# A change to a kernel

A Trainium2 kernel in Tile. Each change is traced through the code before it is run; then its result is given, and at the end why.

## The inputs

From the reference program:

~~~python
D_MODEL = 1024
BATCH = 1
SEQ = 2048
DEPTH = 2
MEM_LEN = 256
MIX_W = D_MODEL
GROUP_W = MIX_W // 4
N_FOX_HEADS = 4
N_SB_HEADS = 4
N_MLA_HEADS = 4
N_MEM_HEADS = 4
HEAD_DIM = GROUP_W // 4
MLA_Q_RANK = 256
MLA_KV_RANK = 128
MLA_NOPE = HEAD_DIM
MLA_ROPE = 32
MLA_V = GROUP_W // N_MLA_HEADS
ROPE_THETA = 10000.0
BLOCK_Q = 128
LN_EPS = 1e-5
RMS_EPS = 1e-6
FOX_FORGET_BIAS_INIT = 3.0
DEEPNORM_ALPHA = (2 * DEPTH) ** 0.25
DEEPNORM_BETA = (8 * DEPTH) ** -0.25
SPLIT_SIZES = (GROUP_W, GROUP_W, GROUP_W, N_FOX_HEADS,
               GROUP_W, GROUP_W, GROUP_W,
               MLA_Q_RANK, MLA_KV_RANK, MLA_ROPE,
               GROUP_W,
               MIX_W)
IN_COLS = sum(SPLIT_SIZES)
kernel_name = 'hybrid_fox_stickbreak_mla_memory_deepnorm'
_drawn_inputs = setup_inputs
def setup_inputs(seed: int = 0) -> dict:
    key = jax.random.key(seed)
    ks = jax.random.split(key, 18)
    f32 = jnp.float32
    nrm = lambda k, shape: jax.random.normal(k, shape, f32)
    return {
        'x': nrm(ks[0], (BATCH, SEQ, D_MODEL)),
        'mem': nrm(ks[1], (BATCH, MEM_LEN, D_MODEL)),
        'ln_in_g': 1.0 + 0.02 * nrm(ks[2], (D_MODEL,)),
        'ln_in_b': 0.02 * nrm(ks[3], (D_MODEL,)),
        'mem_ln_g': 1.0 + 0.02 * nrm(ks[4], (D_MODEL,)),
        'mem_ln_b': 0.02 * nrm(ks[5], (D_MODEL,)),
        'w_in': nrm(ks[6], (DEPTH, D_MODEL, IN_COLS)) * D_MODEL ** -0.5,
        'b_forget': FOX_FORGET_BIAS_INIT + 0.1 * nrm(ks[7], (DEPTH, N_FOX_HEADS)),
        'mla_q_norm_g': 1.0 + 0.02 * nrm(ks[8], (DEPTH, MLA_Q_RANK)),
        'w_mla_q_up': nrm(ks[9], (DEPTH, MLA_Q_RANK, N_MLA_HEADS * (MLA_NOPE + MLA_ROPE))) * MLA_Q_RANK ** -0.5,
        'mla_kv_norm_g': 1.0 + 0.02 * nrm(ks[10], (DEPTH, MLA_KV_RANK)),
        'w_mla_kv_up': nrm(ks[11], (DEPTH, MLA_KV_RANK, N_MLA_HEADS * (MLA_NOPE + MLA_V))) * MLA_KV_RANK ** -0.5,
        'w_mem_kv': nrm(ks[12], (DEPTH, D_MODEL, 2 * GROUP_W)) * D_MODEL ** -0.5,
        'w_out': nrm(ks[13], (DEPTH, MIX_W, D_MODEL)) * (MIX_W ** -0.5 * DEEPNORM_BETA),
        'ln_g': 1.0 + 0.02 * nrm(ks[14], (DEPTH, D_MODEL)),
        'ln_b': 0.02 * nrm(ks[15], (DEPTH, D_MODEL)),
    }
def setup_inputs(seed=0):
    import zlib
    import numpy as np
    out = dict(_drawn_inputs(seed))
    spreads = {}
    factors = {'mem': 3.798,
     'ln_in_g': 2.77,
     'ln_in_b': 2.906,
     'mem_ln_g': 8.0,
     'mem_ln_b': 8.0,
     'b_forget': 64.0,
     'mla_q_norm_g': 8.0,
     'w_mla_q_up': 3.846,
     'mla_kv_norm_g': 8.0,
     'w_mla_kv_up': 3.198,
     'w_mem_kv': 3.494}
    for name, (base, spread) in spreads.items():
        noise = np.random.default_rng([zlib.crc32(name.encode()), seed]).standard_normal(out[name].shape)
        drawn = base * np.exp(spread * noise) if base else spread * noise
        out[name] = __import__('jax').numpy.asarray(drawn.astype(out[name].dtype))
    for name, factor in factors.items():
        out[name] = (out[name] * factor).astype(out[name].dtype)
    return out
~~~

## The kernel

This version passes the check below. Parts that the changes do not touch are left out, as marked.

~~~python
import math
from contextlib import ExitStack
import concourse.bass as bass
import concourse.tile as tile
from concourse import bass_isa, mybir
from concourse.masks import make_identity
from concourse._compat import with_exitstack
F16 = mybir.dt.float16
BF16 = mybir.dt.bfloat16
F32 = mybir.dt.float32
I32 = mybir.dt.int32
AF = mybir.ActivationFunctionType
ALU = mybir.AluOpType
AX = mybir.AxisListType
D = 1024
S = 2048
DEPTH = 2
MEM = 256
P = 128
KC = D // P
NT = S // P
NCH = S // 512
LN_EPS = 1e-5
RMS_EPS = 1e-6
ALPHA = (2 * DEPTH) ** 0.25
HEAD_SCALE = 0.125
MLA_SCALE = 96.0 ** -0.5
EXPM = 0x7F800000
NEG = -1.0e38
C_Q = {"fox": 0, "sb": 772, "mem": 1956}
C_K = {"fox": 256, "sb": 1028}
C_V = {"fox": 512, "sb": 1284}
C_F, C_CQ, C_KR, C_G = 768, 1540, 1924, 2212
E20 = 2.0 ** -20
PAIRS = [("sb", 0), ("sb", 1), ("fox", 0), ("fox", 1), ("mla", 0), ("mla", 1), ("mem", 0), ("mem", 1)]
KCOF = {"fox": 0, "sb": 2, "mla": 4, "mem": 6}
@with_exitstack
def hybrid_kernel(ctx: ExitStack, tc: tile.TileContext, x, mem, ln_in_g, ln_in_b, mem_ln_g, mem_ln_b,
# ... lines 39 to 44 left out
    def pool(name, bufs, space=None):
        if space is None:
            return ctx.enter_context(tc.tile_pool(name=name, bufs=bufs))
        return ctx.enter_context(tc.tile_pool(name=name, bufs=bufs, space=space))
    cp = pool("cp", 1)
    hp = pool("hp", NCH)
    kp = pool("kp", 5)
    vp = pool("vp", 5)
    qp = pool("qp", 2)
    qrp = pool("qrp", 1)
    stp = pool("stp", 2)
    rawp = pool("rawp", 2)
    wp = pool("wp", 4)
    ptp = pool("ptp", 8)
    sbp = pool("sbp", 2)
    phl = pool("phl", 2)
    gp = pool("gp", 1)
    op = pool("op", 1)
    bigp = pool("bigp", 2)
    smp = pool("smp", 6)
    scp = pool("scp", 1)
    ps_s = pool("ps_s", 2, bass.MemoryType.PSUM)
    ps_o = pool("ps_o", 2, bass.MemoryType.PSUM)
    ps_p = pool("ps_p", 2, bass.MemoryType.PSUM)
    dr = pool("dr", 1, bass.MemoryType.DRAM)
    V, A, G, T = nc.vector, nc.scalar, nc.gpsimd, nc.tensor
    dma = nc.sync.dma_start
    dmaT = nc.sync.dma_start_transpose
    uid = [0]
    def nm(s):
        uid[0] += 1
        return f"{s}_{uid[0]}"
    id_bf = cp.tile([P, P], BF16, name="id_bf")
    make_identity(nc, id_bf)
    id_f = cp.tile([P, P], F32, name="id_f")
    make_identity(nc, id_f)
    masks = {}
    for kind, base in (("c", 0), ("s", -1)):
        m = cp.tile([P, P], BF16, name="mask_" + kind)
        G.memset(m, 0.0)
        G.affine_select(m, m, pattern=[[-1, P]], compare_op=ALU.is_ge, fill=NEG, base=base, channel_multiplier=1)
        masks[kind] = m
    one = cp.tile([P, 1], F32, name="one")
    V.memset(one, 1.0)
    sc_all = scp.tile([P, 400], F32, name="sc_all")
    sc_at = [0]
    def sc_tile(n=1):
        sc_at[0] += n
        assert sc_at[0] <= 400
        return sc_all[:, sc_at[0] - n:sc_at[0]]
    def pow2(bound, n=1):
        s, u = sc_tile(n), sc_tile(n)
        V.tensor_scalar(bound, bound, 2.0 ** -90, None, op0=ALU.max)
        V.tensor_scalar(s.bitcast(I32), bound.bitcast(I32), EXPM, EXPM, op0=ALU.bitwise_and, op1=ALU.bitwise_xor)
        V.tensor_scalar(u.bitcast(I32), bound.bitcast(I32), EXPM, None, op0=ALU.bitwise_and)
        V.tensor_scalar(s, s, 2.0 ** 13, None, op0=ALU.mult)
        V.tensor_scalar(u, u, 2.0 ** -14, None, op0=ALU.mult)
        return s, u
    def absmax(dst, src):
        V.tensor_reduce(dst, src, axis=AX.X, op=ALU.max, apply_absolute_value=True)
    def allmax(m, n):
        r = smp.tile([P, 8], F32, name=nm("am"), tag="sm")
        G.partition_all_reduce(r[:, :n], m[:, :n], P, bass_isa.ReduceOp.max)
        return r
    def split(hi, lo, src, s, eng=0):
        A.activation(hi, src, AF.Copy, scale=s)
        V.scalar_tensor_tensor(lo, src, s, hi, op0=ALU.mult, op1=ALU.subtract)
    def wprep(srcs, n=P):
        raws, res = [], []
        m = smp.tile([P, 8], F32, name=nm("wm"), tag="sm")
        for j, src in enumerate(srcs):
            r = rawp.tile([P, KC, n], F32, name=nm("raw"), tag="raw")
            dma(r, src.rearrange("(k p) n -> p k n", p=P))
            absmax(m[:, j:j + 1], r.rearrange("p k n -> p (k n)"))
            raws.append(r)
        if len(srcs) > 1:
            V.tensor_reduce(m[:, 7:8], m[:, :len(srcs)], axis=AX.X, op=ALU.max)
            b = allmax(m[:, 7:8], 1)
        else:
            b = allmax(m, 1)
        s, u = pow2(b[:, 0:1])
        for r in raws:
            w = wp.tile([P, 2, KC, n], F16, name=nm("w"), tag="w")
            split(w[:, 0], w[:, 1], r, s)
            res.append(w)
        return res, s, u
    def bound_gb(g, b, f):
        m = smp.tile([P, 8], F32, name=nm("gb"), tag="sm")
        absmax(m[:, 0:1], g)
        if b is None:
            V.tensor_scalar(m[:, 2:3], m[:, 0:1], f, None, op0=ALU.mult)
        else:
            absmax(m[:, 1:2], b)
            V.tensor_scalar(m[:, 2:3], m[:, 0:1], m[:, 1:2], f, op0=ALU.add, op1=ALU.mult)
        return pow2(m[:, 2:3])
    def rsqrt(v, n):
        y = smp.tile([P, 8], F32, name=nm("ry"), tag="sm")[:, :n]
        t = smp.tile([P, 8], F32, name=nm("rt"), tag="sm")[:, :n]
        V.tensor_scalar(y.bitcast(I32), v.bitcast(I32), 1, None, op0=ALU.logical_shift_right)
        V.tensor_scalar(y.bitcast(I32), y.bitcast(I32), -1.0, float(0x5F3759DF), op0=ALU.mult, op1=ALU.add)
        for _ in range(4):
            V.scalar_tensor_tensor(t, y, 0.5, y, op0=ALU.mult, op1=ALU.mult)
            V.tensor_tensor(t, t, v, op=ALU.mult)
            V.scalar_tensor_tensor(y, t, 1.5, y, op0=ALU.subtract, op1=ALU.mult)
        V.tensor_copy(v, y)
    def load_gb(g, b):
        t = bigp.tile([P, 2, D], F32, name=nm("gb"), tag="big")
        dma(t[:, 0], g.partition_broadcast(P))
        dma(t[:, 1], b.partition_broadcast(P))
        return t
    def layer_norm(xt, gb):
        st = smp.tile([P, 2, 6], F32, name=nm("bst"), tag="bst")
        xv = xt.rearrange("p (a f) -> p a f", a=2)
        for a in range(2):
            V.bn_stats(st[:, a], xv[:, a])
        mv = smp.tile([P, 8], F32, name=nm("mv"), tag="sm")
        V.bn_aggr(mv[:, 0:2], st)
        V.tensor_scalar(mv[:, 2:3], mv[:, 1:2], LN_EPS, None, op0=ALU.add)
        rsqrt(mv[:, 2:3], 1)
        V.tensor_scalar(xt, xt, mv[:, 0:1], mv[:, 2:3], op0=ALU.subtract, op1=ALU.mult)
        G.tensor_tensor(xt, xt, gb[:, 0], op=ALU.mult)
        V.tensor_tensor(xt, xt, gb[:, 1], op=ALU.add)
    def to_T(xt, s, dst_hi, dst_lo):
        h = phl.tile([P, 2, D], F16, name=nm("hl"), tag="phl")
        split(h[:, 0], h[:, 1], xt, s)
        dmaT(dst_hi, h[:, 0])
        dmaT(dst_lo, h[:, 1])
    def mm3(ps, lw, rw, first=True, last=True):
        n = len(lw)
        for k in range(n):
            (lh, ll), (rh, rl) = lw[k], rw[k]
            T.matmul(ps, lh, rh, start=(first and k == 0), stop=False)
            T.matmul(ps, lh, rl, start=False, stop=False)
            T.matmul(ps, ll, rh, start=False, stop=(last and k == n - 1))
    def hilo(ps, s, rows=P, n=512):
        t = stp.tile([P, 2, 512], F16, name=nm("hilo"), tag="hilo")
        A.activation(t[:rows, 0, :n], ps, AF.Copy, scale=s)
        V.scalar_tensor_tensor(t[:rows, 1, :n], ps, s, t[:rows, 0, :n], op0=ALU.mult, op1=ALU.subtract)
        return t
    def k_stack(t, dst, n):
        for h in range(2):
            for a in range(2):
                dma(dst[a * 64:(a + 1) * 64, h, :n], t[h * 64:(h + 1) * 64, a, :n])
    def q_stack(t, dst):
        for h in range(2):
            dma(dst[0:64, h], t[h * 64:(h + 1) * 64])
            dma(dst[64:128, h, 0], t[h * 64:(h + 1) * 64, 1])
            dma(dst[64:128, h, 1], t[h * 64:(h + 1) * 64, 0])
    memTd = dr.tile([P, 2, KC, MEM], F16, name="memTd")
    def mem_prologue():
        gb = load_gb(mem_ln_g, mem_ln_b)
        s, u = bound_gb(gb[:, 0], gb[:, 1], 32.0)
        mt = [ptp.tile([P, KC, MEM], F16, name=nm("memT"), tag="pt") for _ in range(2)]
        for t in range(2):
            xt = rawp.tile([P, D], F32, name=nm("mx"), tag="raw")
            dma(xt, mem[t * P:(t + 1) * P])
            layer_norm(xt, gb)
            to_T(xt, s, mt[0][:, :, t * P:(t + 1) * P], mt[1][:, :, t * P:(t + 1) * P])
        for a in range(2):
            dma(memTd[:, a], mt[a])
        return s, u
    def scores(kind, h, i, b, qs, ks, qr, kr):
        n = min(1024, (i + 1) * P - 1024 * b)
        ps = ps_s.tile([P, 1024], F32, name=nm("s"), tag="s")
# ... lines 209 to 224 left out
        return ps, n
    def emit_T(hl, n, pt, j):
        for a in range(2):
            dmaT(pt[a][:, 0:n // P, j, :], hl[:, a, :n])
    def softmax_tile(kind, h, i, j, qs, ks, qr, kr, fb, sc, nsc, pts):
        sm = smp.tile([P, 8], F32, name=nm("sm"), tag="sm")
        sbt = sbp.tile([P, S], F32, name=nm("sb"), tag="sb")
# ... lines 232 to 248 left out
        for b in range(nb):
            n = min(1024, n_all - 1024 * b)
            src = sbt[:, b * 1024:b * 1024 + n]
            hl = phl.tile([P, 2, 1024], F16, name=nm("hl"), tag="phl")
# ... lines 253 to 255 left out
    def stick_tile(h, i, j, qs, ks, sc, nsc, pts):
        nb = i // 8 + 1
        carry = None
        for b in range(nb - 1, -1, -1):
            ps, n = scores("sb", h, i, b, qs, ks, None, None)
            at = sbp.tile([P, 2, 1024], F32, name=nm("sg"), tag="sb")
            A.activation(at[:, 1, :n], ps[:, :n], AF.Sigmoid, scale=nsc)
            A.activation(at[:, 0, :n], ps[:, :n], AF.Sigmoid, scale=sc)
            keep, w = at[:, 1, :n], at[:, 0, :n]
            V.tensor_tensor_scan(keep[:, ::-1], keep[:, ::-1], keep[:, ::-1],
                                 1.0 if carry is None else carry, op0=ALU.mult, op1=ALU.bypass)
            if carry is None:
                V.tensor_scalar(w[:, n - 1:n], w[:, n - 1:n], 2.0 ** 15, None, op0=ALU.mult)
            else:
                V.tensor_scalar(w[:, n - 1:n], w[:, n - 1:n], carry, 2.0 ** 15, op0=ALU.mult, op1=ALU.mult)
            V.scalar_tensor_tensor(w[:, :n - 1], w[:, :n - 1], 2.0 ** 15, keep[:, 1:n], op0=ALU.mult, op1=ALU.mult)
            if b:
                ct = smp.tile([P, 8], F32, name=nm("cy"), tag="sm")
                V.tensor_copy(ct[:, 0:1], keep[:, 0:1])
                carry = ct[:, 0:1]
            hl = phl.tile([P, 2, 1024], F16, name=nm("hl"), tag="phl")
            G.tensor_scalar(hl[:, 0, :n], w, 1.0, 1.0, op0=ALU.mult, op1=ALU.mult)
            V.tensor_tensor(hl[:, 1, :n], w, hl[:, 0, :n], op=ALU.subtract)
            emit_T(hl, n, pts[b], j)
    def gate_out(o_ps, ncol, og, h):
        tmp = op.tile([64, 512], F32, name=nm("ot"), tag="ot")
        A.copy(tmp[:, :ncol], o_ps[64:128, :ncol])
        V.tensor_tensor(og[h * 64:(h + 1) * 64, :ncol], o_ps[0:64, :ncol], tmp[:, :ncol], op=ALU.add)
    def emit_g(og, sg, ncol, dst):
        V.scalar_tensor_tensor(og[:, :ncol], og[:, :ncol], 2.0 ** -30, sg, op0=ALU.mult, op1=ALU.mult)
        gh = op.tile([P, 2, 512], F16, name=nm("gh"), tag="gh")
        A.copy(gh[:, 0, :ncol], og[:, :ncol])
        V.tensor_tensor(gh[:, 1, :ncol], og[:, :ncol], gh[:, 0, :ncol], op=ALU.subtract)
        dma(dst, gh[:, :, :ncol])
    def layer(l, hT, s_h, u_h, s_m, u_m, ah):
        gd = dr.tile([KC, P, 2, S], F16, name=f"gd{l}")
        qd = dr.tile([2, P, 2, S], F16, name=f"qd{l}")
        kd = dr.tile([2, P, 2, S], F16, name=f"kd{l}")
        rd = dr.tile([2, 64, 2, S], F16, name=f"rd{l}")
        vd = dr.tile([2, NCH, P, 4, 2, P], F16, name=f"vd{l}")
        krd = dr.tile([P, NT, P], F16, name=f"krd{l}")
        fd = dr.tile([4, S], F32, name=f"fd{l}")
        U_G = sc_tile(8)
        W = w_in[l]
        info = {}
        def hops(c, kcs=range(KC)):
            return [(hT[c][:, 0, k, :], hT[c][:, 1, k, :]) for k in kcs]
        def htile(c, t):
            return [(hT[c][:, 0, k, t * P:(t + 1) * P], hT[c][:, 1, k, t * P:(t + 1) * P]) for k in range(KC)]
        def wops(w):
            return [(w[:, 0, k], w[:, 1, k]) for k in range(KC)]
        def S_of(s, u, s_x, u_x):
            S_, U_ = sc_tile(), sc_tile()
            V.tensor_scalar(S_, s, s_x, E20, op0=ALU.mult, op1=ALU.mult)
            V.tensor_scalar(U_, u, u_x, 2.0 ** 20, op0=ALU.mult, op1=ALU.mult)
            return S_, U_
        def latent():
            gqk = bigp.tile([P, 3, P], F32, name=nm("gqk"), tag="big")
            dma(gqk[:, 0:2].rearrange("p a b -> p (a b)"), mla_q_norm_g[l].partition_broadcast(P))
            dma(gqk[:, 2], mla_kv_norm_g[l].partition_broadcast(P))
            s_cq, u_cq = bound_gb(gqk[:, 0:2].rearrange("p a b -> p (a b)"), None, 16.0)
            s_ck, u_ck = bound_gb(gqk[:, 2], None, 16.0)
            V.tensor_scalar(gqk[:, 0:2], gqk[:, 0:2], s_cq, None, op0=ALU.mult)
            V.tensor_scalar(gqk[:, 2], gqk[:, 2], s_ck, None, op0=ALU.mult)
            (w1, w2), s1, u1 = wprep([W[:, C_CQ:C_CQ + P], W[:, C_CQ + P:C_CQ + 2 * P]])
            (w3,), s3, u3 = wprep([W[:, C_CQ + 2 * P:C_CQ + 3 * P]])
            rawt = rawp.tile([P, KC, 36], F32, name=nm("raw"), tag="raw")
            dma(rawt[:, :, 0:32], W[:, C_KR:C_KR + 32].rearrange("(k p) n -> p k n", p=P))
            dma(rawt[:, :, 32:36], W[:, C_F:C_F + 4].rearrange("(k p) n -> p k n", p=P))
            m = smp.tile([P, 8], F32, name=nm("wm"), tag="sm")
# ... lines 326 to 328 left out
            wsm = qrp.tile([P, 2, 800], F16, name=nm("wsm"), tag="qr")
# ... lines 330 to 335 left out
            u_f = sc_tile()
            V.tensor_scalar(u_f, u4, u_h, None, op0=ALU.mult)
            rq = rawp.tile([P, 2, 4, 96], F32, name=nm("raw"), tag="raw")
            dma(rq, w_mla_q_up[l].rearrange("(k p) (h d) -> p k h d", p=P, d=96))
            m = smp.tile([P, 8], F32, name=nm("wm"), tag="sm")
            absmax(m[:, 0:1], rq.rearrange("p k h d -> p (k h d)"))
            b = allmax(m, 1)
            s5, u5 = pow2(b[:, 0:1])
            wq = bigp.tile([P, 2, 2, 2, 256], F16, name=nm("wq"), tag="big")
            for k in range(2):
                for p in range(2):
                    for src, dst in (
                        (rq[:, k, 2 * p:2 * p + 2, 0:64], lambda a: wq[:, a, k, p, 0:128].rearrange("q (h d) -> q h d", h=2)),
                        (rq[:, k, 2 * p:2 * p + 2, 64:96], lambda a: wq[:, a, k, p, 128:192].rearrange("q (h d) -> q h d", h=2)),
                        (rq[:, k, 2 * p:2 * p + 2, 80:96], lambda a: wq[:, a, k, p, 192:256].rearrange("q (h d) -> q h d", h=2)[:, :, 0:16]),
                        (rq[:, k, 2 * p:2 * p + 2, 64:80], lambda a: wq[:, a, k, p, 192:256].rearrange("q (h d) -> q h d", h=2)[:, :, 16:32]),
                    ):
                        split(dst(0), dst(1), src, s5)
            rk = rawp.tile([P, 4, 2, 64], F32, name=nm("raw"), tag="raw")
            dma(rk, w_mla_kv_up[l].rearrange("p (h t d) -> p h t d", h=4, t=2))
            m = smp.tile([P, 8], F32, name=nm("wm"), tag="sm")
# ... lines 357 to 365 left out
            V.tensor_tensor(S_c, S_kn, S_kr, op=ALU.min)
            V.tensor_scalar(a_n, S_c, U_kn, E20, op0=ALU.mult, op1=ALU.mult)
            V.tensor_scalar(a_r, S_c, U_kr, E20, op0=ALU.mult, op1=ALU.mult)
            V.tensor_tensor(sc, U_kn, U_kr, op=ALU.max)
            V.tensor_scalar(sc, sc, U_q, MLA_SCALE, op0=ALU.mult, op1=ALU.mult)
            V.tensor_scalar(nsc, sc, -1.0, None, op0=ALU.mult)
            info["mla"] = (sc, nsc)
            info["mla_v"] = U_kn
            f_all = sbp.tile([4, S], F32, name=nm("fall"), tag="sb")
            for c in range(NCH):
                raw = sbp.tile([P, 4, 420], F32, name=nm("craw"), tag="sb")
                ss = smp.tile([P, 8], F32, name=nm("ss"), tag="sm")
                junk = phl.tile([P, 256], F32, name=nm("junk"), tag="phl")
                for t in range(4):
                    ps = ps_p.tile([P, 512], F32, name=nm("pl"), tag="p")
# ... lines 381 to 393 left out
                cT = [ptp.tile([P, 4, 3, P], F16, name=nm("cT"), tag="pt") for _ in range(2)]
                for t in range(4):
# ... lines 396 to 399 left out
                    hl = phl.tile([P, 2, 384], F16, name=nm("chl"), tag="phl")
# ... lines 401 to 404 left out
                kt = phl.tile([P, 4, P], F16, name=nm("krt"), tag="phl")
                x1, x2 = raw[:, :, 384:400], raw[:, :, 400:416]
                cst = op.tile([P, 2, 4, 16], F32, name=nm("cst"), tag="cst")
# ... lines 408 to 410 left out
                rt = stp.tile([P, 4, 4, 16], F32, name=nm("rrt"), tag="hilo")
# ... lines 412 to 422 left out
                krT = phl.tile([P, 4, P], F16, name=nm("krT"), tag="phl")
                dmaT(krT, kt.rearrange("p t d -> p (t d)"))
                dma(krd[:, 4 * c:4 * c + 4], krT)
                pf = ps_p.tile([P, 512], F32, name=nm("pf"), tag="p")
                for t in range(4):
                    T.transpose(pf[0:4, t * P:(t + 1) * P], raw[:, t, 416:420], id_f)
                A.activation(f_all[:, c * 512:(c + 1) * 512], pf[0:4], AF.Copy, scale=u_f[0:4])
                cs = rawp.tile([P, 512], F32, name=nm("cs"), tag="raw")
                dma(cs, cs_d[:, c * 512:(c + 1) * 512])
                def crow(b):
                    return cT[0][:, :, b, :], cT[1][:, :, b, :]
                for p in range(2):
                    ps = ps_p.tile([P, 512], F32, name=nm("pq"), tag="p")
                    mm3(ps, [(wq[:, 0, k, p, 0:128], wq[:, 1, k, p, 0:128]) for k in range(2)], [crow(0), crow(1)])
                    t = hilo(ps, E20)
                    dma(qd[p, :, :, c * 512:(c + 1) * 512], t)
                    ps = ps_p.tile([P, 512], F32, name=nm("pr"), tag="p")
                    mm3(ps, [(wq[:, 0, k, p, 128:256], wq[:, 1, k, p, 128:256]) for k in range(2)], [crow(0), crow(1)])
                    r1 = op.tile([64, 512], F32, name=nm("r1"), tag="og")
                    r2 = op.tile([64, 512], F32, name=nm("r2"), tag="ot")
# ... lines 443 to 447 left out
                    ps = ps_p.tile([P, 512], F32, name=nm("pk"), tag="p")
# ... lines 449 to 451 left out
                    ps = ps_p.tile([P, 512], F32, name=nm("pv"), tag="p")
                    for t4 in range(4):
                        mm3(ps[:, t4 * P:(t4 + 1) * P], [(cT[0][:, t4, 2], cT[1][:, t4, 2])],
                            [tuple(wk[:, a, 1, 2 * p:2 * p + 2].rearrange("q h d -> q (h d)") for a in range(2))])
                    vt = v_evac(ps)
                    dma(vd[p, c], vt)
            bf = scp.tile([4, 1], F32, name=nm("bf"), tag=nm("bf"))
            dma(bf, b_forget[l].rearrange("(h o) -> h o", o=1))
            A.activation(f_all, f_all, AF.Identity, bias=bf)
            t = sbp.tile([4, S], F32, name=nm("ft"), tag="sb")
            A.activation(t, f_all, AF.Abs)
            A.activation(t, t, AF.Exp, scale=-1.0)
            A.activation(t, t, AF.Ln, bias=1.0)
            V.scalar_tensor_tensor(f_all, f_all, 0.0, t, op0=ALU.min, op1=ALU.subtract)
            V.tensor_tensor_scan(f_all, f_all, f_all, 0.0, op0=ALU.add, op1=ALU.bypass)
            dma(fd, f_all)
        def v_evac(ps):
            vt = vp.tile([P, 4, 2, P], F16, name=nm("v"), tag="v")
            src = ps.rearrange("p (a d) -> p a d", d=64)
            dv = vt.rearrange("p t h d -> p (t h) d")
            A.activation(dv[:, :, 0:64], src, AF.Copy, scale=E20)
            V.scalar_tensor_tensor(dv[:, :, 64:128], src, E20, dv[:, :, 0:64], op0=ALU.mult, op1=ALU.subtract)
            return vt
        def pair(kind, p):
            kc = KCOF[kind] + p
            ks, vs = [], []
            (wg,), sgw, ugw = wprep([W[:, C_G + kc * P:C_G + (kc + 1) * P]])
            S_g, U_g = S_of(sgw, ugw, s_h, u_h)
            u_g = sc_tile()
            V.tensor_scalar(u_g, ugw, u_h, None, op0=ALU.mult)
            fb = [None, None]
            kr = None
            if kind == "mla":
                sc, nsc = info["mla"]
                U_v = info["mla_v"]
                kr = bigp.tile([P, NT, P], F16, name=nm("kr"), tag="big")
                dma(kr, krd)
            else:
                (wq,), sq, uq = wprep([W[:, C_Q[kind] + p * P:C_Q[kind] + (p + 1) * P]])
                S_q, U_q = S_of(sq, uq, s_h, u_h)
                if kind == "mem":
                    (wk,), sk, uk = wprep([w_mem_kv[l][:, p * P:(p + 1) * P]])
                    (wv,), sv, uv = wprep([w_mem_kv[l][:, 256 + p * P:256 + (p + 1) * P]])
                    sx, ux = s_m, u_m
                else:
                    (wk,), sk, uk = wprep([W[:, C_K[kind] + p * P:C_K[kind] + (p + 1) * P]])
                    (wv,), sv, uv = wprep([W[:, C_V[kind] + p * P:C_V[kind] + (p + 1) * P]])
                    sx, ux = s_h, u_h
                S_k, U_k = S_of(sk, uk, sx, ux)
                S_v, U_v = S_of(sv, uv, sx, ux)
                sc, nsc = sc_tile(), sc_tile()
                V.tensor_scalar(sc, U_q, U_k, HEAD_SCALE, op0=ALU.mult, op1=ALU.mult)
                V.tensor_scalar(nsc, sc, -1.0, None, op0=ALU.mult)
            V.tensor_scalar(U_G[:, kc:kc + 1], U_v, U_g, 2.0 ** 15, op0=ALU.mult, op1=ALU.mult)
            if kind == "fox":
                isc = sc_tile()
                V.tensor_scalar(isc, S_q, S_k, -8.0, op0=ALU.mult, op1=ALU.mult)
                for h in range(2):
                    f = bigp.tile([P, S], F32, name=nm("fb"), tag="big")
                    dma(f, fd[2 * p + h:2 * p + h + 1, :].partition_broadcast(P))
                    V.tensor_scalar(f, f, isc, None, op0=ALU.mult)
                    fb[h] = f
            if kind == "mem":
                mT = [ptp.tile([P, KC, MEM], F16, name=nm("memT"), tag="pt") for _ in range(2)]
# ... lines 516 to 518 left out
                ps = ps_p.tile([P, 512], F32, name=nm("pk"), tag="p")
                mm3(ps[:, :MEM], wops(wk), mo)
                t = hilo(ps[:, :MEM], E20, n=MEM)
                km = kp.tile([P, 2, 512], F16, name=nm("k"), tag="k")
                k_stack(t, km, MEM)
                vm = vp.tile([P, 4, 2, P], F16, name=nm("v"), tag="v")
                ps = ps_p.tile([P, 512], F32, name=nm("pv"), tag="p")
                for t in range(2):
                    mm3(ps[:, t * P:(t + 1) * P], [(a[:, t * P:(t + 1) * P], b[:, t * P:(t + 1) * P]) for a, b in mo], wops(wv))
                src = ps[:, :256].rearrange("p (a d) -> p a d", d=64)
                dv = vm.rearrange("p t h d -> p (t h) d")[:, 0:4]
                A.activation(dv[:, :, 0:64], src, AF.Copy, scale=E20)
                V.scalar_tensor_tensor(dv[:, :, 64:128], src, E20, dv[:, :, 0:64], op0=ALU.mult, op1=ALU.subtract)
            for c in range(NCH):
                qs = qp.tile([P, 2, 2, 512], F16, name=nm("q"), tag="q")
                qr = None
                if kind == "mla":
                    sl = slice(c * 512, (c + 1) * 512)
                    kst = kp.tile([P, 2, 512], F16, name=nm("k"), tag="k")
                    qr = qrp.tile([P, 2, 512], F16, name=nm("qr"), tag="qr")
# ... lines 539 to 547 left out
                    vt = vp.tile([P, 4, 2, P], F16, name=nm("v"), tag="v")
# ... lines 549 to 551 left out
                else:
                    if kind != "mem":
                        ps = ps_p.tile([P, 512], F32, name=nm("pk"), tag="p")
                        mm3(ps, wops(wk), hops(c))
                        t = hilo(ps, E20)
                        kst = kp.tile([P, 2, 512], F16, name=nm("k"), tag="k")
                        k_stack(t, kst, 512)
                        ks.append(kst)
                    ps = ps_p.tile([P, 512], F32, name=nm("pq"), tag="p")
                    mm3(ps, wops(wq), hops(c))
                    t = hilo(ps, E20)
                    q_stack(t, qs)
                    if kind != "mem":
                        ps = ps_p.tile([P, 512], F32, name=nm("pv"), tag="p")
                        for t in range(4):
                            mm3(ps[:, t * P:(t + 1) * P], htile(c, t), wops(wv))
                        vs.append(v_evac(ps))
                ps = ps_p.tile([P, 512], F32, name=nm("pg"), tag="p")
                mm3(ps, wops(wg), hops(c))
                sgm = stp.tile([P, 512], F32, name=nm("sgm"), tag="hilo")
                A.activation(sgm, ps, AF.Sigmoid, scale=u_g)
                sg = gp.tile([P, 512], F32, name=nm("sg"), tag="sg")
                V.scalar_tensor_tensor(sg, ps, E20, sgm, op0=ALU.mult, op1=ALU.mult)
                if kind == "mem":
                    og = op.tile([P, 512], F32, name=nm("og"), tag="og")
                    for h in range(2):
                        ps = ps_s.tile([P, 1024], F32, name=nm("s"), tag="s")
# ... lines 579 to 583 left out
                        sm = smp.tile([P, 16], F32, name=nm("smm"), tag="smm")
                        V.tensor_reduce(sm[:, 0:4], psv, axis=AX.X, op=ALU.max)
                        V.tensor_scalar(sm[:, 4:8], sm[:, 0:4], nsc, None, op0=ALU.mult)
                        pe = sbp.tile([P, 4, MEM], F32, name=nm("pe"), tag="sb")
# ... lines 588 to 592 left out
                        hl = phl.tile([P, 2, 1024], F16, name=nm("hl"), tag="phl")
                        for j in range(4):
                            G.tensor_scalar(hl[:, 0, j * MEM:(j + 1) * MEM], pe[:, j], sm[:, 12 + j:13 + j], 1.0, op0=ALU.mult, op1=ALU.mult)
                            V.scalar_tensor_tensor(hl[:, 1, j * MEM:(j + 1) * MEM], pe[:, j], sm[:, 12 + j:13 + j],
                                                   hl[:, 0, j * MEM:(j + 1) * MEM], op0=ALU.mult, op1=ALU.subtract)
                        pt = [ptp.tile([P, 4, 2, P], F16, name=nm("pt"), tag="pt") for _ in range(2)]
                        for a in range(2):
                            dmaT(pt[a].rearrange("p j k q -> p (j k) q"), hl[:, a])
                        o = ps_o.tile([P, 512], F32, name=nm("o"), tag="o")
                        for n, (a, k) in enumerate(((0, 0), (1, 0), (1, 1), (0, 1))):
                            m = 64 if a else 128
                            T.matmul(o[0:m], vm[:, k, h, 0:m], pt[a][:, :, k, :], start=(n == 0), stop=(n == 3))
                        gate_out(o, 512, og, h)
                    emit_g(og, sg, 512, gd[kc, :, :, c * 512:(c + 1) * 512])
                    continue
                for g in (2 * c, 2 * c + 1):
                    og = op.tile([P, 512], F32, name=nm("og"), tag="og")
                    nb = (2 * g + 1) // 8 + 1
                    for h in range(2):
                        pts = [[ptp.tile([P, 8, 2, P], F16, name=nm("pt"), tag="pt") for _ in range(2)] for _ in range(nb)]
                        for j in range(2):
                            i = 2 * g + j
                            if kind == "sb":
                                stick_tile(h, i, j, qs, ks, sc, nsc, pts)
                            else:
                                softmax_tile(kind, h, i, j, qs, ks, qr, kr, fb[h], sc, nsc, pts)
                        o = ps_o.tile([P, 512], F32, name=nm("o"), tag="o")
                        nk = 2 * g + 2
                        seq = [(0, 0)] + [(1, k) for k in range(nk)] + [(0, k) for k in range(1, nk)]
                        for n, (a, k) in enumerate(seq):
                            j0 = 0 if k <= 2 * g else 1
                            m = 64 if a else 128
                            T.matmul(o[0:m, j0 * P:256], vs[k // 4][:, k % 4, h, 0:m],
                                     pts[k // 8][a][:, k % 8, j0:, :].rearrange("p j q -> p (j q)"),
                                     start=(n == 0), stop=(n == len(seq) - 1))
                        gate_out(o, 256, og, h)
                    emit_g(og, sg[:, (g % 2) * 256:(g % 2 + 1) * 256], 256, gd[kc, :, :, g * 256:(g + 1) * 256])
        for idx, (kind, p) in enumerate(PAIRS):
            if idx == 1:
                latent()
            pair(kind, p)
        gb = load_gb(ln_g[l], ln_b[l])
        last = l == DEPTH - 1
        if not last:
            s_n, u_n = bound_gb(gb[:, 0], gb[:, 1], 32.0)
        mx = smp.tile([P, 8], F32, name=nm("wm"), tag="sm")
        for k in range(KC):
            r = rawp.tile([P, D], F32, name=nm("raw"), tag="raw")
            dma(r, w_out[l][k * P:(k + 1) * P, :])
            absmax(mx[:, k:k + 1], r)
        V.tensor_tensor(mx, mx, U_G, op=ALU.mult)
        V.tensor_reduce(mx[:, 0:1], mx, axis=AX.X, op=ALU.max)
        b = allmax(mx, 1)
        s_o, u_o = pow2(b[:, 0:1])
        fk = sc_tile(8)
        V.tensor_scalar(fk, U_G, s_o, None, op0=ALU.mult)
        wo = []
        for k in range(KC):
            r = rawp.tile([P, D], F32, name=nm("raw"), tag="raw")
            dma(r, w_out[l][k * P:(k + 1) * P, :])
            w = ptp.tile([P, 2, D], F16, name=nm("wo"), tag="pt")
            split(w[:, 0], w[:, 1], r, fk[:, k:k + 1])
            wo.append(w)
        hTn = None
        ahn = None
        if not last:
            hTn = [None] * NCH
            ahn = dr.tile([S, D], F32, name=f"ah{l + 1}")
        for c2 in range(8):
            gc = sbp.tile([P, KC, 2, 256], F16, name=nm("gc"), tag="sb")
            for a in range(2):
                dma(gc[:, :, a], gd[:, :, a, c2 * 256:(c2 + 1) * 256].rearrange("k p t -> p k t"))
            for t in range(2):
                tt = c2 * 2 + t
                ps = ps_s.tile([P, 1024], F32, name=nm("y"), tag="s")
# ... lines 668 to 673 left out
                yt = rawp.tile([P, D], F32, name=nm("yt"), tag="raw")
# ... lines 675 to 684 left out
    def finish_h(yt, tt, s, hTn, ahn):
        c, j = tt // 4, tt % 4
        if j == 0:
            hTn[c] = hp.tile([P, 2, KC, 512], F16, name=nm("hT"), tag="hT")
        to_T(yt, s, hTn[c][:, 0, :, j * P:(j + 1) * P], hTn[c][:, 1, :, j * P:(j + 1) * P])
        A.mul(yt, yt, ALPHA)
        dma(ahn[tt * P:(tt + 1) * P, :], yt)
    gb = load_gb(ln_in_g, ln_in_b)
    s_h, u_h = bound_gb(gb[:, 0], gb[:, 1], 32.0)
    hT = [None] * NCH
    ah = dr.tile([S, D], F32, name="ah0")
    for tt in range(NT):
        xt = rawp.tile([P, D], F32, name=nm("xt"), tag="raw")
# ... lines 698 to 705 left out
_INS = ['x', 'mem', 'ln_in_g', 'ln_in_b', 'mem_ln_g', 'mem_ln_b', 'w_in', 'b_forget', 'mla_q_norm_g',
        'w_mla_q_up', 'mla_kv_norm_g', 'w_mla_kv_up', 'w_mem_kv', 'w_out', 'ln_g', 'ln_b']
_OUTS = [((1, 2048, 1024), 'float32')]
def _rope_tables():
    import numpy as np
    half = 16
    inv = (10000.0 ** (-np.arange(half) / half)).astype(np.float32)
    ang = np.arange(S, dtype=np.float32)[:, None] * inv[None, :]
    cos = np.cos(ang.astype(np.float64)).astype(np.float32)
    sin = np.sin(ang.astype(np.float64)).astype(np.float32)
    tok = lambda a: np.ascontiguousarray(a.reshape(NT, P, half).transpose(1, 0, 2))
    c2 = np.concatenate([cos, cos], axis=1).T
    s2 = np.concatenate([-sin, sin], axis=1).T
    return tok(cos), tok(sin), np.ascontiguousarray(np.concatenate([c2, c2, s2, s2], axis=0))
def kernel(**inputs):
# ... lines 721 to 729 left out
    for name, a in named:
        arrays[name] = a
        args.append(nc.dram_tensor(name, a.shape, _mybir.dt.from_np(a.dtype), kind="ExternalInput").ap())
    for i, (shape, dtype) in enumerate(_OUTS):
        dt = _mybir.dt.from_np(_np.dtype(dtype))
        args.append(nc.dram_tensor(f"out_{i}_dram", shape, dt, kind="ExternalOutput").ap())
# ... lines 736 to 741 left out
~~~

## The check

Each version is built for the chip and then run in the instruction-level simulator with its race detector on. The run must end, and the outputs must be finite and agree with the reference within bounds. A version can fail by a data race, a semaphore race, a deadlock, NaN or inf, wrong values, a read of memory that it has not written, or a refusal by the build. The simulator fills memory that was never written with NaN and refuses most reads of bytes that still belong to an earlier tile. Tile gives a tile its slot at its first write; tiles of one tag take their slots in the order in which the code first writes them, while other ready work may be reordered; a deadlock over slots is found when the kernel is built.

## Change 1, to the kernel above

~~~diff
--- before.py
+++ after.py
@@ -52,15 +52,14 @@
     vp = pool("vp", 5)
     qp = pool("qp", 2)
     qrp = pool("qrp", 1)
-    stp = pool("stp", 2)
+    stp = pool("stp", 3)
     rawp = pool("rawp", 2)
     wp = pool("wp", 4)
-    ptp = pool("ptp", 8)
-    sbp = pool("sbp", 2)
+    ptp = pool("ptp", 7)
+    sbp = pool("sbp", 4)
     phl = pool("phl", 2)
-    gp = pool("gp", 1)
+    gp = pool("gp", 2)
     op = pool("op", 1)
-    bigp = pool("bigp", 2)
     smp = pool("smp", 6)
     scp = pool("scp", 1)
     ps_s = pool("ps_s", 2, bass.MemoryType.PSUM)
@@ -148,7 +147,7 @@
             V.scalar_tensor_tensor(y, t, 1.5, y, op0=ALU.subtract, op1=ALU.mult)
         V.tensor_copy(v, y)
     def load_gb(g, b):
-        t = bigp.tile([P, 2, D], F32, name=nm("gb"), tag="big")
+        t = sbp.tile([P, 2, D], F32, name=nm("gb"), tag="sb")
         dma(t[:, 0], g.partition_broadcast(P))
         dma(t[:, 1], b.partition_broadcast(P))
         return t
@@ -161,9 +160,8 @@
         V.bn_aggr(mv[:, 0:2], st)
         V.tensor_scalar(mv[:, 2:3], mv[:, 1:2], LN_EPS, None, op0=ALU.add)
         rsqrt(mv[:, 2:3], 1)
-        V.tensor_scalar(xt, xt, mv[:, 0:1], mv[:, 2:3], op0=ALU.subtract, op1=ALU.mult)
-        G.tensor_tensor(xt, xt, gb[:, 0], op=ALU.mult)
-        V.tensor_tensor(xt, xt, gb[:, 1], op=ALU.add)
+        V.scalar_tensor_tensor(xt, xt, mv[:, 0:1], gb[:, 0], op0=ALU.subtract, op1=ALU.mult)
+        V.scalar_tensor_tensor(xt, xt, mv[:, 2:3], gb[:, 1], op0=ALU.mult, op1=ALU.add)
     def to_T(xt, s, dst_hi, dst_lo):
         h = phl.tile([P, 2, D], F16, name=nm("hl"), tag="phl")
         split(h[:, 0], h[:, 1], xt, s)
@@ -264,28 +262,26 @@
             keep, w = at[:, 1, :n], at[:, 0, :n]
             V.tensor_tensor_scan(keep[:, ::-1], keep[:, ::-1], keep[:, ::-1],
                                  1.0 if carry is None else carry, op0=ALU.mult, op1=ALU.bypass)
-            if carry is None:
-                V.tensor_scalar(w[:, n - 1:n], w[:, n - 1:n], 2.0 ** 15, None, op0=ALU.mult)
-            else:
-                V.tensor_scalar(w[:, n - 1:n], w[:, n - 1:n], carry, 2.0 ** 15, op0=ALU.mult, op1=ALU.mult)
-            V.scalar_tensor_tensor(w[:, :n - 1], w[:, :n - 1], 2.0 ** 15, keep[:, 1:n], op0=ALU.mult, op1=ALU.mult)
+            if carry is not None:
+                G.tensor_scalar(w[:, n - 1:n], w[:, n - 1:n], carry, 1.0, op0=ALU.mult, op1=ALU.mult)
+            G.tensor_tensor(w[:, :n - 1], w[:, :n - 1], keep[:, 1:n], op=ALU.mult)
             if b:
                 ct = smp.tile([P, 8], F32, name=nm("cy"), tag="sm")
                 V.tensor_copy(ct[:, 0:1], keep[:, 0:1])
                 carry = ct[:, 0:1]
             hl = phl.tile([P, 2, 1024], F16, name=nm("hl"), tag="phl")
-            G.tensor_scalar(hl[:, 0, :n], w, 1.0, 1.0, op0=ALU.mult, op1=ALU.mult)
-            V.tensor_tensor(hl[:, 1, :n], w, hl[:, 0, :n], op=ALU.subtract)
+            A.activation(hl[:, 0, :n], w, AF.Copy, scale=2.0 ** 15)
+            V.scalar_tensor_tensor(hl[:, 1, :n], w, 2.0 ** 15, hl[:, 0, :n], op0=ALU.mult, op1=ALU.subtract)
             emit_T(hl, n, pts[b], j)
     def gate_out(o_ps, ncol, og, h):
         tmp = op.tile([64, 512], F32, name=nm("ot"), tag="ot")
         A.copy(tmp[:, :ncol], o_ps[64:128, :ncol])
         V.tensor_tensor(og[h * 64:(h + 1) * 64, :ncol], o_ps[0:64, :ncol], tmp[:, :ncol], op=ALU.add)
     def emit_g(og, sg, ncol, dst):
-        V.scalar_tensor_tensor(og[:, :ncol], og[:, :ncol], 2.0 ** -30, sg, op0=ALU.mult, op1=ALU.mult)
+        G.tensor_tensor(og[:, :ncol], og[:, :ncol], sg, op=ALU.mult)
         gh = op.tile([P, 2, 512], F16, name=nm("gh"), tag="gh")
         A.copy(gh[:, 0, :ncol], og[:, :ncol])
-        V.tensor_tensor(gh[:, 1, :ncol], og[:, :ncol], gh[:, 0, :ncol], op=ALU.subtract)
+        G.tensor_tensor(gh[:, 1, :ncol], og[:, :ncol], gh[:, 0, :ncol], op=ALU.subtract)
         dma(dst, gh[:, :, :ncol])
     def layer(l, hT, s_h, u_h, s_m, u_m, ah):
         gd = dr.tile([KC, P, 2, S], F16, name=f"gd{l}")
@@ -295,6 +291,8 @@
         vd = dr.tile([2, NCH, P, 4, 2, P], F16, name=f"vd{l}")
         krd = dr.tile([P, NT, P], F16, name=f"krd{l}")
         fd = dr.tile([4, S], F32, name=f"fd{l}")
+        fld = dr.tile([4, S], F32, name=f"fld{l}")
+        sgd = dr.tile([KC, P, S], F32, name=f"sgd{l}")
         U_G = sc_tile(8)
         W = w_in[l]
         info = {}
@@ -310,7 +308,8 @@
             V.tensor_scalar(U_, u, u_x, 2.0 ** 20, op0=ALU.mult, op1=ALU.mult)
             return S_, U_
         def latent():
-            gqk = bigp.tile([P, 3, P], F32, name=nm("gqk"), tag="big")
+            lat = sbp.tile([P, S], F32, name=nm("lat"), tag="sb")
+            gqk = lat[:, 1024:1024 + 384].rearrange("p (a b) -> p a b", a=3)
             dma(gqk[:, 0:2].rearrange("p a b -> p (a b)"), mla_q_norm_g[l].partition_broadcast(P))
             dma(gqk[:, 2], mla_kv_norm_g[l].partition_broadcast(P))
             s_cq, u_cq = bound_gb(gqk[:, 0:2].rearrange("p a b -> p (a b)"), None, 16.0)
@@ -341,7 +340,7 @@
             absmax(m[:, 0:1], rq.rearrange("p k h d -> p (k h d)"))
             b = allmax(m, 1)
             s5, u5 = pow2(b[:, 0:1])
-            wq = bigp.tile([P, 2, 2, 2, 256], F16, name=nm("wq"), tag="big")
+            wq = lat.bitcast(F16)[:, 0:2048].rearrange("p (a k c n) -> p a k c n", a=2, k=2, c=2)
             for k in range(2):
                 for p in range(2):
                     for src, dst in (
@@ -371,7 +370,6 @@
             V.tensor_scalar(nsc, sc, -1.0, None, op0=ALU.mult)
             info["mla"] = (sc, nsc)
             info["mla_v"] = U_kn
-            f_all = sbp.tile([4, S], F32, name=nm("fall"), tag="sb")
             for c in range(NCH):
                 raw = sbp.tile([P, 4, 420], F32, name=nm("craw"), tag="sb")
                 ss = smp.tile([P, 8], F32, name=nm("ss"), tag="sm")
@@ -426,7 +424,9 @@
                 pf = ps_p.tile([P, 512], F32, name=nm("pf"), tag="p")
                 for t in range(4):
                     T.transpose(pf[0:4, t * P:(t + 1) * P], raw[:, t, 416:420], id_f)
-                A.activation(f_all[:, c * 512:(c + 1) * 512], pf[0:4], AF.Copy, scale=u_f[0:4])
+                fl = stp.tile([4, 512], F32, name=nm("fl"), tag="hilo")
+                A.activation(fl, pf[0:4], AF.Copy, scale=u_f[0:4])
+                dma(fld[:, c * 512:(c + 1) * 512], fl)
                 cs = rawp.tile([P, 512], F32, name=nm("cs"), tag="raw")
                 dma(cs, cs_d[:, c * 512:(c + 1) * 512])
                 def crow(b):
@@ -455,6 +455,16 @@
                             [tuple(wk[:, a, 1, 2 * p:2 * p + 2].rearrange("q h d -> q (h d)") for a in range(2))])
                     vt = v_evac(ps)
                     dma(vd[p, c], vt)
+        def v_evac(ps):
+            vt = vp.tile([P, 4, 2, P], F16, name=nm("v"), tag="v")
+            src = ps.rearrange("p (a d) -> p a d", d=64)
+            dv = vt.rearrange("p t h d -> p (t h) d")
+            A.activation(dv[:, :, 0:64], src, AF.Copy, scale=E20)
+            V.scalar_tensor_tensor(dv[:, :, 64:128], src, E20, dv[:, :, 0:64], op0=ALU.mult, op1=ALU.subtract)
+            return vt
+        def forget():
+            f_all = sbp.tile([4, S], F32, name=nm("fall"), tag="sb")
+            dma(f_all, fld)
             bf = scp.tile([4, 1], F32, name=nm("bf"), tag=nm("bf"))
             dma(bf, b_forget[l].rearrange("(h o) -> h o", o=1))
             A.activation(f_all, f_all, AF.Identity, bias=bf)
@@ -465,26 +475,28 @@
             V.scalar_tensor_tensor(f_all, f_all, 0.0, t, op0=ALU.min, op1=ALU.subtract)
             V.tensor_tensor_scan(f_all, f_all, f_all, 0.0, op0=ALU.add, op1=ALU.bypass)
             dma(fd, f_all)
-        def v_evac(ps):
-            vt = vp.tile([P, 4, 2, P], F16, name=nm("v"), tag="v")
-            src = ps.rearrange("p (a d) -> p a d", d=64)
-            dv = vt.rearrange("p t h d -> p (t h) d")
-            A.activation(dv[:, :, 0:64], src, AF.Copy, scale=E20)
-            V.scalar_tensor_tensor(dv[:, :, 64:128], src, E20, dv[:, :, 0:64], op0=ALU.mult, op1=ALU.subtract)
-            return vt
+        U_g, U_V = [None] * KC, [None] * KC
+        def gate(kc):
+            (wg,), sgw, ugw = wprep([W[:, C_G + kc * P:C_G + (kc + 1) * P]])
+            U_g[kc] = S_of(sgw, ugw, s_h, u_h)[1]
+            u_g = sc_tile()
+            V.tensor_scalar(u_g, ugw, u_h, None, op0=ALU.mult)
+            for c in range(NCH):
+                ps = ps_p.tile([P, 512], F32, name=nm("pg"), tag="p")
+                mm3(ps, wops(wg), hops(c))
+                sgm = stp.tile([P, 512], F32, name=nm("sgm"), tag="hilo")
+                A.activation(sgm, ps, AF.Sigmoid, scale=u_g)
+                V.scalar_tensor_tensor(sgm, ps, 2.0 ** -50, sgm, op0=ALU.mult, op1=ALU.mult)
+                dma(sgd[kc, :, c * 512:(c + 1) * 512], sgm)
         def pair(kind, p):
             kc = KCOF[kind] + p
             ks, vs = [], []
-            (wg,), sgw, ugw = wprep([W[:, C_G + kc * P:C_G + (kc + 1) * P]])
-            S_g, U_g = S_of(sgw, ugw, s_h, u_h)
-            u_g = sc_tile()
-            V.tensor_scalar(u_g, ugw, u_h, None, op0=ALU.mult)
             fb = [None, None]
             kr = None
             if kind == "mla":
                 sc, nsc = info["mla"]
                 U_v = info["mla_v"]
-                kr = bigp.tile([P, NT, P], F16, name=nm("kr"), tag="big")
+                kr = sbp.tile([P, NT, P], F16, name=nm("kr"), tag="sb")
                 dma(kr, krd)
             else:
                 (wq,), sq, uq = wprep([W[:, C_Q[kind] + p * P:C_Q[kind] + (p + 1) * P]])
@@ -502,12 +514,15 @@
                 sc, nsc = sc_tile(), sc_tile()
                 V.tensor_scalar(sc, U_q, U_k, HEAD_SCALE, op0=ALU.mult, op1=ALU.mult)
                 V.tensor_scalar(nsc, sc, -1.0, None, op0=ALU.mult)
-            V.tensor_scalar(U_G[:, kc:kc + 1], U_v, U_g, 2.0 ** 15, op0=ALU.mult, op1=ALU.mult)
+            U_V[kc] = U_v
             if kind == "fox":
                 isc = sc_tile()
                 V.tensor_scalar(isc, S_q, S_k, -8.0, op0=ALU.mult, op1=ALU.mult)
+                if p == 0:
+                    forget()
+                    info["fb"] = [sbp.tile([P, S], F32, name=nm("fb"), tag="sb") for _ in range(2)]
                 for h in range(2):
-                    f = bigp.tile([P, S], F32, name=nm("fb"), tag="big")
+                    f = info["fb"][h]
                     dma(f, fd[2 * p + h:2 * p + h + 1, :].partition_broadcast(P))
                     V.tensor_scalar(f, f, isc, None, op0=ALU.mult)
                     fb[h] = f
@@ -566,12 +581,8 @@
                         for t in range(4):
                             mm3(ps[:, t * P:(t + 1) * P], htile(c, t), wops(wv))
                         vs.append(v_evac(ps))
-                ps = ps_p.tile([P, 512], F32, name=nm("pg"), tag="p")
-                mm3(ps, wops(wg), hops(c))
-                sgm = stp.tile([P, 512], F32, name=nm("sgm"), tag="hilo")
-                A.activation(sgm, ps, AF.Sigmoid, scale=u_g)
                 sg = gp.tile([P, 512], F32, name=nm("sg"), tag="sg")
-                V.scalar_tensor_tensor(sg, ps, E20, sgm, op0=ALU.mult, op1=ALU.mult)
+                dma(sg, sgd[kc, :, c * 512:(c + 1) * 512])
                 if kind == "mem":
                     og = op.tile([P, 512], F32, name=nm("og"), tag="og")
                     for h in range(2):
@@ -600,8 +611,8 @@
                             dmaT(pt[a].rearrange("p j k q -> p (j k) q"), hl[:, a])
                         o = ps_o.tile([P, 512], F32, name=nm("o"), tag="o")
                         for n, (a, k) in enumerate(((0, 0), (1, 0), (1, 1), (0, 1))):
-                            m = 64 if a else 128
-                            T.matmul(o[0:m], vm[:, k, h, 0:m], pt[a][:, :, k, :], start=(n == 0), stop=(n == 3))
+                            r0, r1 = (64 * k, 64 * k + 64) if a else (0, 128)
+                            T.matmul(o[r0:r1], vm[:, k, h, 0:r1 - r0], pt[a][:, :, k, :], start=(n == 0), stop=(n == 3))
                         gate_out(o, 512, og, h)
                     emit_g(og, sg, 512, gd[kc, :, :, c * 512:(c + 1) * 512])
                     continue
@@ -621,16 +632,21 @@
                         seq = [(0, 0)] + [(1, k) for k in range(nk)] + [(0, k) for k in range(1, nk)]
                         for n, (a, k) in enumerate(seq):
                             j0 = 0 if k <= 2 * g else 1
-                            m = 64 if a else 128
-                            T.matmul(o[0:m, j0 * P:256], vs[k // 4][:, k % 4, h, 0:m],
+                            r0, r1 = (64 * (k % 2), 64 * (k % 2) + 64) if a else (0, 128)
+                            T.matmul(o[r0:r1, j0 * P:256], vs[k // 4][:, k % 4, h, 0:r1 - r0],
                                      pts[k // 8][a][:, k % 8, j0:, :].rearrange("p j q -> p (j q)"),
                                      start=(n == 0), stop=(n == len(seq) - 1))
                         gate_out(o, 256, og, h)
                     emit_g(og, sg[:, (g % 2) * 256:(g % 2 + 1) * 256], 256, gd[kc, :, :, g * 256:(g + 1) * 256])
         for idx, (kind, p) in enumerate(PAIRS):
             if idx == 1:
+                for kc in range(KC):
+                    gate(kc)
+            if idx == 2:
                 latent()
             pair(kind, p)
+        for kc in range(KC):
+            V.tensor_scalar(U_G[:, kc:kc + 1], U_V[kc], U_g[kc], 2.0 ** 15, op0=ALU.mult, op1=ALU.mult)
         gb = load_gb(ln_g[l], ln_b[l])
         last = l == DEPTH - 1
         if not last:
@@ -650,7 +666,8 @@
         for k in range(KC):
             r = rawp.tile([P, D], F32, name=nm("raw"), tag="raw")
             dma(r, w_out[l][k * P:(k + 1) * P, :])
-            w = ptp.tile([P, 2, D], F16, name=nm("wo"), tag="pt")
+            w = (ptp.tile([P, 2, D], F16, name=nm("wo"), tag="pt") if k < 6 else
+                 wp.tile([P, 2, D], F16, name=nm("wo"), tag="w"))
             split(w[:, 0], w[:, 1], r, fk[:, k:k + 1])
             wo.append(w)
         hTn = None
~~~

### Trace

1. Hunks in order.
- Pools: `stp` 2→3, `ptp` 8→7, `sbp` 2→4, `gp` 1→2, `bigp` removed.
- `load_gb`: tag "big" becomes "sb".
- `layer_norm`: three operations become two fused ones.
- `stick_tile`: the factor 2^15 moves to the split, and products move to `G`.
- `emit_g`: two operations move to `G`, and 2^-30 is dropped.
- `layer`: new DRAM tiles `fld` and `sgd`.
- `latent`: `gqk` and `wq` become views of `lat`; `f_all` becomes per-chunk `fl`, stored to `fld`.
- `v_evac` moves; `forget` and `gate` are new.
- `pair`: gate weights removed, `kr` and `fb` move to tag "sb", `sg` is loaded from `sgd`.
- PV matmuls: low-part rows alternate 0:64 and 64:128.
- Driver loop: all gates at `idx == 1`, `latent` at `idx == 2`, `U_G` after the loop.
- `wo`: six tiles on "pt", two on "w".

2. Space. "big" held 2 × 8192 bytes (`fb` is [P, S] F32), which leaves. "sb" gains 2 × 8192, "hilo" gains 2048, "sg" gains 2048, "pt" loses 4096 ([8, 2, 128] F16). The net is zero bytes per partition.

3. `layer_norm`. `(x - mean) * g`, then `* rstd + b`, equals the old `((x - mean) * rstd) * g + b`. All operands are in SBUF and start at partition 0, so the quadrant hazard does not arise.

4. `stick_tile`. Does the 2^15 survive once? `w` is now sigmoid times the kept product, and `A.activation(hl[:, 0, :n], w, AF.Copy, scale=2.0 ** 15)` applies it, with the low part using the same constant. The `G` operations touch only `at` and `ct`, both SBUF. `w[:, :n - 1]` and `keep[:, 1:n]` are different halves of `at`. For the last column, `carry` multiplies it before the new `carry` is assigned. Values agree with the old ones.

5. `emit_g` and the gate scale. Before: 2^-30 × (ps × 2^-20 × sigmoid). Now `gate` stores ps × 2^-50 × sigmoid. Equal. `og` and `sg` lie in SBUF, so `G` may read them.

6. `lat` views. `wq` takes F16 elements 0:2048, bytes 0 to 4095; 2·2·2·256 = 2048 fits. `gqk` starts at F32 element 1024, byte 4096, and ends at byte 5632 of 8192. No overlap.

7. "sb" slots. In `latent`, `lat` is held and one `raw` turns over per chunk. In `fox`, `forget` first writes `f_all` and `t`, then the two `fb` tiles are written; once `dma(fd, f_all)` is done the first two slots come free for score tiles, while `info["fb"]` holds two through both fox pairs. In `mla`, `kr` holds one. Four slots serve each of these. Part of `softmax_tile` is left out; it shows one "sb" tile per call.

8. "pt" slots. For g=0, nb = 1, two tiles per head; for g=7, nb = 15//8 + 1 = 2, four tiles. Seven suffice. For `wo`, six on "pt" and two on "w"; both tiles are 4096 bytes, matching [2, 8, 128] F16. No user of "pt" follows in that layer while they are held, in the printed lines.

9. PV matmuls. Are rows 64:128 reset and written first? The first entry (0, 0) has `start=True`, `r0, r1 = 0, 128` and `j0 = 0`, so it clears and writes all 128 partitions by 256 columns. For k=1, a=1, rows 64:128 then accumulate vhi × plo; `gate_out` adds the two halves, so the sum is unchanged. Middle k=2 goes to 0:64, last k=nk-1 (odd) to 64:128. Output start 64 is one of the column positions that the Trainium skill's TensorE page allows. All these matmuls are on one engine and in order.

10. `U_G`. `U_V[kc]` is filled by eight `pair` calls and `U_g[kc]` by eight `gate` calls; the product is formed after the loop and before `mx` uses it. `pair` no longer reads `U_g`. The count of `sc_tile` columns per gate stays 2 + 2 + 1.

11. `fld`. Who writes it before `dma(f_all, fld)`? `latent` runs at idx 2, before `pair("fox", 0)`, and writes four chunks of 512 columns covering 2048. `latent` also precedes the mla pairs' use of `info["mla"]`. Ordered.

12. `sgd`. Who writes its bytes before `dma(sg, sgd[kc, :, c * 512:(c + 1) * 512])`? The only writer is `gate`: `dma(sgd[kc, :, c * 512:(c + 1) * 512], sgm)`. The driver runs:
- idx 0: neither `if` is taken; `pair("sb", 0)` runs with kc = KCOF["sb"] + 0 = 2.
- idx 1: `gate(0)` to `gate(7)`, then `pair("sb", 1)` with kc = 3.
- idx 2: `latent()`, `pair("fox", 0)` with kc = 0.

So at idx 0, c=0, the load reads `sgd[2, :, 0:512]` of `sgd0`, and nothing has written `sgd0` in program order. The same holds for c = 1, 2, 3. For idx 1 to 7 the writes come earlier and close the question.

13. Could the scheduler let `gate(2)` go first? Dependencies follow code order: the load comes first, so the later store in `gate(2)` is a write after a read and must wait for the load. No reordering supplies the data. Layer 1 has its own tile, `sgd1`, with the same fault. The tile is fresh DRAM from pool `dr`, not an input, so no prior content exists either.

14. How it shows. `sgd0` has its first access as a read, before any write. Either this is refused as a read of a tile never written, or NaN from the fill goes into `sg`, through `emit_g` into `gh` and `gd`, and on to the output. The former is met earlier. A slot deadlock is conceivable, but no printed line shows it.

15. Weighing. Steps 2 to 11 leave no fault standing. Step 12 is certain on every schedule: the first pair loads its gate from DRAM one iteration before the gates are computed. The forecast is a failure as a read of memory that was never written, with NaN as the next most likely label.

Verdict before the run: it reads memory that it has not written, or goes out of bounds (chance of passing: 3 in 100).

### Result

The version produced NaN or inf.

~~~text
NonfiniteError: sgd0_787 has 65536 nan elements, 100%
~~~

## Trying a fix

Step 12 found this fault. The message names its layer-0 tile `sgd0`; 65536 elements is 128 × 512, one `sg` load, and 100% means that none of it was written. Every `gate` call must precede `pair("sb", 0)`, so the gate loop belongs at `idx == 0`.

~~~diff
--- before.py
+++ after.py
@@ -640,5 +640,5 @@
                     emit_g(og, sg[:, (g % 2) * 256:(g % 2 + 1) * 256], 256, gd[kc, :, :, g * 256:(g + 1) * 256])
         for idx, (kind, p) in enumerate(PAIRS):
-            if idx == 1:
+            if idx == 0:
                 for kc in range(KC):
                     gate(kc)
~~~

All eight `gate` calls now store their rows of `sgd0` and `sgd1` before any pair loads them, and all four `hT` chunks exist by then. A gate holds one "w" tile at a time, so no slot demand grows, and the `sc_tile` count is unchanged. The remaining risk is a second fault in `latent`, the shared "sb" slots or the PV row split that the early stop hid; the recount shows none. Chance of passing: 85 in 100.

The patched version passed the check.

The run confirms that stores before the loads end the failure; the patched version was not run on a chip. This cures the fault. "Every `gate` call must precede `pair("sb", 0)`" is too wide: only the stores of `gate(2)` must come before the loads in that pair, since the other rows are loaded from idx 1 on. The patch gives up the place of the other seven gates after the first pair. By the same order, calling `gate(2)` at idx 0 and the other seven at idx 1 would also do. No hunk was tested alone.

## Why change 1 failed

The rule comes from the code: a load from a fresh DRAM tile, not an input, needs a store to the same bytes earlier in program order, and a later store cannot supply it. Before the change `pair` computed `sg` from its own `ps` and `sgm` just before using it, in the same chunk, so no such order had to be arranged.

A chip would meet the same fault: the first pair would gate with whatever DRAM held there, in both layers (not run).

The trace in hindsight. The forecast was right about the cause; the NaN was only its second-ranked symptom. Step 12 decided it. Step 14 is false where it says "The former is met earlier": the NaN was reported, with no refusal of an unwritten read. Its other route, through `gh` and `gd` to the output, was not needed, since the message names the `sgd0` tile itself. Its deadlock remark was a guess, and the result settles that this version built and ran. Step 7 rested partly on left-out lines of `softmax_tile`. Steps 2, 6 and 9 recount correctly. The pass of the patched version supports steps 2 to 11, as those changes remain in it.

To carry over. When a value computed inside a loop is moved to a precomputing pass through DRAM, run the first trip by hand and check that the pass is called before the first load, not one iteration later.
